# Input projection on the tensor engine: placement of the first RMS-norm sum among the opening weight units, and the loop over units 1 to 5

A Trainium2 kernel in raw Bass, reviewed for correctness before it was run.

## The reference

~~~python
import jax, jax.numpy as jnp
from jax import lax
import numpy as np
D_MODEL = 2048
BATCH = 1
SEQ = 512
DEPTH = 1
D_PLE = 256
RMS_EPS = 1e-6
POOL_WINDOWS = (2, 4, 8, 16)
N_POOL_GROUPS = 4
POOL_GROUP_DIM = 128
D_POOL = N_POOL_GROUPS * POOL_GROUP_DIM
N_HEADS = 12
QK_NOPE_DIM = 128
QK_ROPE_DIM = 64
QK_HEAD_DIM = QK_NOPE_DIM + QK_ROPE_DIM
V_HEAD_DIM = 128
Q_LORA_RANK = 512
KV_LORA_RANK = 512
D_ATTN = N_HEADS * V_HEAD_DIM
ROPE_THETA = 10000.0
Q_BLOCK = 128
D_MIX = D_POOL + D_ATTN
D_IN = D_POOL + Q_LORA_RANK + KV_LORA_RANK + QK_ROPE_DIM
PEER_HEADS = 8
PEER_N_KEYS = 128
PEER_N_EXPERTS = PEER_N_KEYS * PEER_N_KEYS
PEER_TOPK = 16
PEER_HALF_DIM = 128
PEER_QUERY_DIM = 2 * PEER_HALF_DIM
PEER_TOKEN_CHUNK = 128
PEER_V_SCALE = 0.5
kernel_name = "hymba_pool_mla_peer_block"
def rmsnorm(x, g):
    xf = x.astype(jnp.float32)
    y = xf * lax.rsqrt(jnp.mean(xf * xf, axis=-1, keepdims=True) + RMS_EPS)
    return (y * g.astype(jnp.float32)).astype(x.dtype)
def rope_tables(positions):
    inv_freq = ROPE_THETA ** (-jnp.arange(0, QK_ROPE_DIM, 2, dtype=jnp.float32) / QK_ROPE_DIM)
    ang = positions.astype(jnp.float32)[..., None] * inv_freq
    return jnp.cos(ang), jnp.sin(ang)
def apply_rope(x, cos, sin):
    half = x.shape[-1] // 2
    x1, x2 = x[..., :half], x[..., half:]
    c = cos.astype(x.dtype)
    s = sin.astype(x.dtype)
    return jnp.concatenate([x1 * c - x2 * s, x2 * c + x1 * s], axis=-1)
def pool_mixer(xp, pool_w, pool_scale):
    b, s, _ = xp.shape
    xg = xp.astype(jnp.float32).reshape(b, s, N_POOL_GROUPS, POOL_GROUP_DIM)
    csum = jnp.cumsum(xg, axis=1)
    t = jnp.arange(s)
    outs = []
    for gi, w in enumerate(POOL_WINDOWS):
        c = csum[:, :, gi]
        lag = jnp.pad(c[:, :s - w], ((0, 0), (w, 0), (0, 0)))
        cnt = jnp.minimum(t + 1, w).astype(jnp.float32)[None, :, None]
        outs.append((c - lag) / cnt - xg[:, :, gi])
    pooled = jnp.stack(outs, axis=2).astype(xp.dtype)
    mixed = jnp.einsum('bsgc,gcd->bsgd', pooled, pool_w).reshape(b, s, D_POOL)
    return mixed * pool_scale
def mla_attention(q_c, kv_c, k_r, q_norm_g, w_uq, kv_norm_g, w_ukv, cos, sin):
    b, s, _ = q_c.shape
    q = (rmsnorm(q_c, q_norm_g) @ w_uq).reshape(b, s, N_HEADS, QK_HEAD_DIM)
    q_nope = q[..., :QK_NOPE_DIM]
    q_rope = apply_rope(q[..., QK_NOPE_DIM:], cos[:, :, None], sin[:, :, None])
    kv = (rmsnorm(kv_c, kv_norm_g) @ w_ukv).reshape(b, s, N_HEADS, QK_NOPE_DIM + V_HEAD_DIM)
    k_nope = kv[..., :QK_NOPE_DIM]
    v = kv[..., QK_NOPE_DIM:]
    k_rope = apply_rope(k_r, cos, sin)
    scale = QK_HEAD_DIM ** -0.5
    outs = []
    for qb in range(s // Q_BLOCK):
        q0 = qb * Q_BLOCK
        kend = q0 + Q_BLOCK
        sc = (jnp.einsum('bqhd,bkhd->bhqk', q_nope[:, q0:kend], k_nope[:, :kend])
              + jnp.einsum('bqhr,bkr->bhqk', q_rope[:, q0:kend], k_rope[:, :kend]))
        sc = sc.astype(jnp.float32) * scale
        causal = jnp.arange(kend)[None, :] <= (q0 + jnp.arange(Q_BLOCK))[:, None]
        sc = jnp.where(causal, sc, jnp.float32(-1e30))
        pr = jax.nn.softmax(sc, axis=-1).astype(v.dtype)
        outs.append(jnp.einsum('bhqk,bkhd->bqhd', pr, v[:, :kend]))
    o = jnp.concatenate(outs, axis=1)
    return o.reshape(b, s, D_ATTN)
def peer_ffn(xn, wq, sub_keys, u, v):
    b, s, d = xn.shape
    t = b * s
    xt = xn.reshape(t, d)
    q = (xt @ wq).reshape(t, PEER_HEADS, 2, PEER_HALF_DIM)
    sc = jnp.einsum('thpc,hpnc->thpn', q, sub_keys).astype(jnp.float32)
    top_v, top_i = lax.top_k(sc, PEER_TOPK)
    kk = PEER_TOPK * PEER_TOPK
    cand_v = (top_v[:, :, 0, :, None] + top_v[:, :, 1, None, :]).reshape(t, PEER_HEADS, kk)
    cand_id = (top_i[:, :, 0, :, None] * PEER_N_KEYS + top_i[:, :, 1, None, :]).reshape(t, PEER_HEADS, kk)
    best_v, best_pos = lax.top_k(cand_v, PEER_TOPK)
    expert = jnp.take_along_axis(cand_id, best_pos, axis=-1)
    gate = jax.nn.softmax(best_v, axis=-1).astype(xn.dtype)
    n_chunks = t // PEER_TOKEN_CHUNK
    def chunk_fn(args):
        xc, ec, gc = args
        hc = jnp.einsum('cd,chkd->chk', xc, u[ec])
        ac = gc * jax.nn.gelu(hc)
        return jnp.einsum('chk,chkd->cd', ac, v[ec])
    out = lax.map(chunk_fn, (
        xt.reshape(n_chunks, PEER_TOKEN_CHUNK, d),
        expert.reshape(n_chunks, PEER_TOKEN_CHUNK, PEER_HEADS, PEER_TOPK),
        gate.reshape(n_chunks, PEER_TOKEN_CHUNK, PEER_HEADS, PEER_TOPK)))
    return out.reshape(b, s, d)
def setup_inputs(seed: int = 0) -> dict:
    key = jax.random.key(seed)
    ks = jax.random.split(key, 24)
    f32 = jnp.float32
    nrm = lambda k, shape, sc: jax.random.normal(k, shape, f32) * sc
    gain = lambda k, shape: 1.0 + 0.02 * jax.random.normal(k, shape, f32)
    L = DEPTH
    return {
        "x": jax.random.normal(ks[0], (BATCH, SEQ, D_MODEL), f32),
        "p": jax.random.normal(ks[1], (DEPTH, BATCH, SEQ, D_PLE), f32),
        "positions": jnp.broadcast_to(jnp.arange(SEQ, dtype=jnp.int32), (BATCH, SEQ)),
        "mix_norm_g": gain(ks[2], (L, D_MODEL)),
        "w_in": nrm(ks[3], (L, D_MODEL, D_IN), D_MODEL ** -0.5),
        "pool_w": nrm(ks[4], (L, N_POOL_GROUPS, POOL_GROUP_DIM, POOL_GROUP_DIM), POOL_GROUP_DIM ** -0.5),
        "pool_scale": gain(ks[5], (L, D_POOL)),
        "q_norm_g": gain(ks[6], (L, Q_LORA_RANK)),
        "w_uq": nrm(ks[7], (L, Q_LORA_RANK, N_HEADS * QK_HEAD_DIM), Q_LORA_RANK ** -0.5),
        "kv_norm_g": gain(ks[8], (L, KV_LORA_RANK)),
        "w_ukv": nrm(ks[9], (L, KV_LORA_RANK, N_HEADS * (QK_NOPE_DIM + V_HEAD_DIM)), KV_LORA_RANK ** -0.5),
        "w_o": nrm(ks[10], (L, D_MIX, D_MODEL), D_MIX ** -0.5),
        "ffn_norm_g": gain(ks[11], (L, D_MODEL)),
        "peer_wq": nrm(ks[12], (L, D_MODEL, PEER_HEADS * PEER_QUERY_DIM), D_MODEL ** -0.5),
        "peer_sub_keys": nrm(ks[13], (L, PEER_HEADS, 2, PEER_N_KEYS, PEER_HALF_DIM), PEER_HALF_DIM ** -0.5),
        "peer_u": nrm(ks[14], (L, PEER_N_EXPERTS, D_MODEL), D_MODEL ** -0.5),
        "peer_v": nrm(ks[15], (L, PEER_N_EXPERTS, D_MODEL), PEER_V_SCALE),
        "ple_norm_g": gain(ks[16], (L, D_MODEL)),
        "ple_w_gate": nrm(ks[17], (L, D_MODEL, D_MODEL), D_MODEL ** -0.5),
        "ple_w_proj": nrm(ks[18], (L, D_PLE, D_MODEL), D_PLE ** -0.5),
        "final_norm_g": gain(ks[19], (D_MODEL,)),
    }
def reference(x, p, positions, mix_norm_g, w_in, pool_w, pool_scale, q_norm_g, w_uq,
              kv_norm_g, w_ukv, w_o, ffn_norm_g, peer_wq, peer_sub_keys, peer_u, peer_v,
              ple_norm_g, ple_w_gate, ple_w_proj, final_norm_g):
    cos, sin = rope_tables(positions)
    h = x
    o1 = D_POOL
    o2 = o1 + Q_LORA_RANK
    o3 = o2 + KV_LORA_RANK
    for i in range(DEPTH):
        z = rmsnorm(h, mix_norm_g[i]) @ w_in[i]
        y_pool = pool_mixer(z[..., :o1], pool_w[i], pool_scale[i])
        y_attn = mla_attention(z[..., o1:o2], z[..., o2:o3], z[..., o3:],
                               q_norm_g[i], w_uq[i], kv_norm_g[i], w_ukv[i], cos, sin)
        h = h + jnp.concatenate([y_pool, y_attn], axis=-1) @ w_o[i]
        h = h + peer_ffn(rmsnorm(h, ffn_norm_g[i]), peer_wq[i], peer_sub_keys[i], peer_u[i], peer_v[i])
        gate = jax.nn.sigmoid(rmsnorm(h, ple_norm_g[i]) @ ple_w_gate[i])
        h = h + gate * (p[i] @ ple_w_proj[i])
    return rmsnorm(h, final_norm_g)
_drawn_inputs = setup_inputs
def setup_inputs(seed=0):
    import zlib
    import numpy as np
    out = dict(_drawn_inputs(seed))
    spreads = {}
    factors = {'pool_scale': 18.488,
     'q_norm_g': 5.738,
     'kv_norm_g': 4.477,
     'ple_norm_g': 64.0,
     'final_norm_g': 8.472,
     'ffn_norm_g': 5.907}
    for name, (base, spread) in spreads.items():
        noise = np.random.default_rng([zlib.crc32(name.encode()), seed]).standard_normal(out[name].shape)
        drawn = base * np.exp(spread * noise) if base else spread * noise
        out[name] = __import__('jax').numpy.asarray(drawn.astype(out[name].dtype))
    for name, factor in factors.items():
        out[name] = (out[name] * factor).astype(out[name].dtype)
    return out
~~~

## The kernel before

This version passed the check below.

Parts that the change does not touch are left out, as marked.

~~~python
from contextlib import ExitStack
import concourse.bass as bass
import numpy as np
from concourse import mybir
F32 = mybir.dt.float32
F32R = mybir.dt.float32r
BF16 = mybir.dt.bfloat16
U32 = mybir.dt.uint32
I32 = mybir.dt.int32
ALU = mybir.AluOpType
ACT = mybir.ActivationFunctionType
AX = mybir.AxisListType
P = 128
T = 512
D = 2048
DC = D // P
TC = T // P
EPS = 1e-6
HEADS = 12
LC = 512 // P
QK = 192
SCALE = QK ** -0.5
WINDOWS = (2, 4, 8, 16)
PH = 8
TOPK = 16
NK = 128
HK = PH * TOPK
D_PLE = 256
U_IN = 0
N_IN = 13
U_HEAD0 = U_IN + N_IN
HEAD_HALF = 6
U_V = U_HEAD0 + 1
N_V = HEADS // 4
U_HEAD = U_V + N_V - 1
U_WO = U_HEAD + HEADS
U_WQ = U_WO + DC
GROUP = 4
N_GROUPS = NK // GROUP
U_ALONE = U_WQ + 2 * PH + 2 * (PH - 1)
ALONE = 3
U_BLOCK = U_ALONE + ALONE
U_PEER = U_WQ + 2 * PH + N_GROUPS
PER_GROUP = 7
N_PEER = PER_GROUP * N_GROUPS
U_PROJ = U_PEER + N_PEER
U_GATE = U_PROJ + 2
N_UNITS = U_GATE + DC
C_IDENT, C_IOTA, C_MASK, C_DUP = 0, 128, 256, 384
C_GAIN = 512
G_MIX, G_FFN, G_PLE, G_FIN, G_Q, G_KV, G_POOL = (C_GAIN + o for o in (0, 16, 32, 48, 64, 68, 72))
N_GAIN = 76
TB = 32
N_TB = T // TB
OH = 8
def build_block(nc, x_t, p_t, positions, gains, consts, rope_cols, pool_inv, w_in, pool_w, w_head, w_v,
                w_o, w_q, keys, u_t, v, w_proj, w_gate, out_t):
    ctx = ExitStack()
    with ctx:
        base = (nc.sbuf_base + 63) // 64 * 64
        h_dram = nc.dram_tensor("spilled_scores", (N_GROUPS, P, T), F32, kind="Internal").ap()
        g_dram = nc.dram_tensor("gate_matrix", (N_TB, P, NK, TB), F32, kind="Internal").ap()
        def at(name, offset, shape, dtype=F32):
            return nc.alloc_sbuf_tensor_at(name, shape, dtype, offset=base + offset)
        K = 1024
# ... lines 66 to 69 left out
        h = at("h", h_at, [P, DC, T])
        x1_hi = at("x1_hi", one, [P, DC, T], F32R)
        v_all = at("v_all", one, [P, DC, T])
        x1_lo = at("x1_lo", one + 32 * K, [P, DC, T], F32R)
        x2_hi = at("x2_hi", two, [P, DC, T], F32R)
        x2_lo = at("x2_lo", two + 32 * K, [P, DC, T], F32R)
        ident = at("ident", rest, [P, P])
        iota = at("iota", rest + 512, [P, P])
        ones = at("ones", rest + K, [P, P])
        ident_b = at("ident_b", rest + K + 512, [P, P], BF16)
        mask_b = at("mask_b", rest + K + 768, [P, P], BF16)
# ... lines 81 to 91 left out
        sq_x = at("sq_x", two, [P, DC, T])
        x_acc = at("x_acc", two + 32 * K, [P, T])
        pos_i = at("pos_i", two + 34 * K, [P, T], I32)
        ang = at("ang", two + 36 * K, [P, T])
# ... lines 96 to 151 left out
        bank = [ctx.enter_context(nc.psum_tensor(f"bank{i}", [P, T], F32)) for i in range(8)]
        def sem(name):
            return ctx.enter_context(nc.semaphore(name))
# ... lines 155 to 164 left out
        sq_ready = sem("sq_ready")
        pool_step = sem("pool_step")
        win_step = sem("win_step")
        rope_step = sem("rope_step")
        rope_sin = sem("rope_sin")
        stat_sum, stat_var, stat_std, stat_inv = (sem(f"stat_{n}") for n in ("sum", "var", "std", "inv"))
        in_out = sem("in_out")
        lat_sq = sem("lat_sq")
# ... lines 173 to 196 left out
        y_hi = sem("y_hi")
        y_ready = sem("y_ready")
        h_ready = sem("h_ready")
        x2_hi_ready = sem("x2_hi_ready")
        x2_ready = sem("x2_ready")
        h_sq = sem("h_sq")
        acc_step = sem("acc_step")
        keys_in = sem("keys_in")
        q_ready = sem("q_ready")
        s_done = sem("s_done")
        s_ready = sem("s_ready")
        topk_step = sem("topk_step")
        pick_ready = sem("pick_ready")
        picked_ready = sem("picked_ready")
        gate_in = sem("gate_in")
        gate_exp = sem("gate_exp")
        spill_out = sem("spill_out")
        spill_stored = sem("spill_stored")
        h_in = [sem(f"h_in{i}") for i in range(2)]
        hk_turned = sem("hk_turned")
        hk_ready = sem("hk_ready")
        oh_i = sem("oh_i")
        oh_g = sem("oh_g")
        oh_j = sem("oh_j")
        g_done = sem("g_done")
        g_out = sem("g_out")
        g_stored = [sem(f"g_stored{i}") for i in range(2)]
        g_in = [sem(f"g_in{i}") for i in range(2)]
        e_scaled, e_gelu, e_gated, e_hi, e_ready = (
            sem(f"e_{n}") for n in ("scaled", "gelu", "gated", "hi", "ready"))
        v_done = sem("v_done")
        v_added = sem("v_added")
        p_in = sem("p_in")
        p_hi, p_ready = sem("p_hi"), sem("p_ready")
        x3_hi_ready, x3_ready, h3_sq = (sem(f"x3_{n}") for n in ("hi", "ready", "sq"))
        proj_done, act_proj_out, dve_proj_out = sem("proj_done"), sem("act_proj_out"), sem("dve_proj_out")
        gate_pre, gate_sig, gate_mul, h_end = (sem(f"gate_{n}") for n in ("pre", "sig", "mul", "end"))
        end_sq = sem("end_sq")
        fin_ready = sem("fin_ready")
        out_stored = sem("out_stored")
        PER_TOPK = 20
        ROPE_STEPS = 11
        ACC = DC + 1
        def a_slot(m, par):
            return m if m or not par else GROUP
        def head_block(j):
            return j if j < HEAD_HALF else j - HEAD_HALF + 8
        def chunk(tensor, n):
            if isinstance(n, int):
                return tensor[:, n, :]
            return tensor[:, bass.ds(n, 1), :].rearrange("p a t -> p (a t)")
        def peer_unit(g, k):
            return g * PER_GROUP + U_PEER + 1 + k
        def peer_slot(k, par):
            return (U_PEER + 1 + k + par) % 2
        ORDER = (1, 3, 2)
        def spilled(n):
            return n * GROUP + GROUP - 1
        block = ctx.enter_context(nc.Block())
        @block.sync
        def _(sp):
            def load_unit(u, halves, parts=(0, 1)):
                for s in parts:
                    if not isinstance(u, int) or u > 0:
                        sp.wait_ge(lo_ready, 2 * u - 1 + s)
                    dst, src = halves(s)
                    sp.dma_start(dst, src).then_inc(raw_loaded[s], 16)
            def packed(w, n):
                return lambda s: (raw[s][:, :, :], w[n, :, 8 * s:8 * s + 8, :])
            def v_part(g, quarter):
                vr = v.rearrange("(g m e) (q c) -> g q e m c", g=N_GROUPS, m=GROUP, q=4)
                return lambda s: (raw[s][:, :, :].rearrange("p (m c) e -> p m (c e)", m=2),
                                  vr[g, quarter, :, 2 * s:2 * s + 2, :])
            sp.dma_start(gain[:, :], gains).then_inc(small_in, 16)
            for i in range(4):
                if i < 2:
                    load_unit(0, packed(w_in, 0), parts=(i,))
                sp.dma_start(h[:, 4 * i:4 * i + 4, :], x_t[:, 4 * i:4 * i + 4, :]).then_inc(x_in[i], 16)
            sp.dma_start(ident[:, :], consts[:, C_IDENT:C_IDENT + P]).then_inc(const_in, 16)
            sp.dma_start(iota[:, :], consts[:, C_IOTA:C_IOTA + P]).then_inc(const_in, 16)
            sp.dma_start(mask_f[:, :], consts[:, C_MASK:C_MASK + P]).then_inc(const_in, 16)
            sp.dma_start(dup[:, :], consts[:, C_DUP:C_DUP + P]).then_inc(const_in, 16)
            sp.dma_start(rope_c[:, :], rope_cols).then_inc(const_in, 16)
            sp.dma_start(p_inv[:, :, :], pool_inv).then_inc(const_in, 16)
            sp.dma_start(pool_wt[:, :, :], pool_w).then_inc(const_in, 16)
            sp.dma_start(pos_i[:, :], positions.to_broadcast([P, T])).then_inc(const_in, 16)
            with sp.Fori(1, N_IN) as n:
                load_unit(n, packed(w_in, n))
            def head_w(n):
                return lambda s: (raw[s][:, 0:HEAD_HALF, :], w_head[n, :, HEAD_HALF * s:HEAD_HALF * (s + 1), :])
            load_unit(U_HEAD0, head_w(0))
            for n in range(N_V):
                load_unit(U_V + n, packed(w_v, n))
            load_unit(U_HEAD + 1, head_w(1))
            sp.wait_ge(pool_mixed, 4)
            for i in range(4):
                sp.dma_start(h[:, 4 * i:4 * i + 4, :], x_t[:, 4 * i:4 * i + 4, :]).then_inc(x_again, 16)
            with sp.Fori(2, HEADS) as n:
                load_unit(n + U_HEAD, head_w(n))
            with sp.Fori(0, DC) as n:
                load_unit(n + U_WO, packed(w_o, n))
            load_unit(U_WQ, packed(w_q, 0))
            sp.wait_ge(weights_used, U_WQ)
            sp.dma_start(k_all[:, :, :], keys).then_inc(keys_in, 16)
            load_unit(U_WQ + 1, packed(w_q, 1))
            with sp.Fori(1, PH) as i:
                for k in range(2):
                    load_unit(4 * i + U_WQ - 2 + 2 * k, packed(w_q, 2 * i + k))
                    load_unit(4 * i + U_WQ - 1 + 2 * k, packed(u_t, spilled(2 * i - 2 + k)))
            for n in range(ALONE + 2):
                load_unit(U_ALONE + n, packed(u_t, spilled(2 * (PH - 1) + n)))
            def store_block(b, s):
                sp.wait_ge(g_out, (TB // OH) * 2 * (b + 1))
                sp.dma_start(g_dram[b], g_blk[s][:, :, :]).then_inc(g_stored[s], 16)
            with sp.Fori(0, N_TB // 2 - 2) as b2:
                for s in range(2):
                    load_unit(2 * b2 + s + U_BLOCK + 2, packed(u_t, spilled(2 * b2 + s + 2 * PH + 3)))
                    store_block(2 * b2 + s, s)
            load_unit(U_PEER - 1, packed(u_t, spilled(N_GROUPS - 1)))
            store_block(N_TB - 4, 0)
            for n in range(3):
                load_unit(U_PEER + n, packed(u_t, n))
                store_block(N_TB - 3 + n, (n + 1) % 2)
            for s in range(2):
                sp.wait_ge(g_stored[s], 16 * (N_TB // 2))
            sp.wait_ge(spill_stored, 16 * N_GROUPS)
            def load_g(g, par):
                sp.dma_start(g_tile[par][:, :, :, :],
                             g_dram[:, :, bass.ds(g * GROUP, GROUP), :].rearrange("b j i t -> j b i t")
                             ).then_inc(g_in[par], 16)
                sp.dma_start(h_pre[par][:, :], h_dram[g]).then_inc(h_in[par], 16)
            def peer_group(g, par, first=False, last=False):
                if not first:
                    for m in range(1, GROUP - 1):
                        load_unit(peer_unit(g, m - 1), packed(u_t, g * GROUP + m))
                if first:
                    load_unit(peer_unit(g, 2), packed(u_t, (g + 1) * GROUP))
                    load_g(g + 1, 1 - par)
                elif not last:
                    sp.wait_ge(e_gated, GROUP * g)
                    load_g(g + 1, 1 - par)
                    load_unit(peer_unit(g, 2), packed(u_t, (g + 1) * GROUP))
                for q in range(4):
                    load_unit(peer_unit(g, 3 + q - (1 if last else 0)), v_part(g, q))
            load_g(0, 0)
            peer_group(0, 0, first=True)
            sp.dma_start(pt[:, :, :], p_t).then_inc(p_in, 16)
            peer_group(1, 1)
            with sp.Fori(1, N_GROUPS // 2 - 1) as g2:
                peer_group(2 * g2, 0)
                peer_group(2 * g2 + 1, 1)
            peer_group(N_GROUPS - 2, 0)
            peer_group(N_GROUPS - 1, 1, last=True)
            for n in range(2):
                load_unit(U_PROJ + n, packed(w_proj, n))
            with sp.Fori(0, DC) as n:
                load_unit(n + U_GATE, packed(w_gate, n))
            for i in range(DC // 2):
                sp.wait_ge(fin_ready, 2 * i + 2)
                sp.dma_start(out_t[:, 2 * i:2 * i + 2, :], proj[:, 2 * i:2 * i + 2, :]).then_inc(out_stored, 16)
            sp.wait_ge(out_stored, 16 * (DC // 2))
        @block.tensor
        def _(pe):
            def passes(out, blk, slot, m_hi, m_lo, first, last):
                pe.matmul(out, w_hi[slot][:, blk, :], m_hi, start=first, stop=False)
                pe.matmul(out, w_hi[slot][:, blk, :], m_lo, start=False, stop=False)
                return pe.matmul(out, w_lo[slot][:, blk, :], m_hi, start=False, stop=last)
            def half_in(u, s):
                pe.wait_ge(lo_ready, 2 * u + 1 + s)
            def unit(u, slot, out, x_hi, x_lo, before=None, quarter_done=None):
                for b in range(16):
                    if b % 8 == 0:
                        half_in(u, b // 8)
                    if before:
                        before(b)
                    mm = passes(out[:, :], b, slot, x_hi[:, b, :], x_lo[:, b, :], b == 0, b == 15)
                    if b == 15:
                        mm.then_inc(weights_used, 1)
                    if quarter_done and b % 4 == 3:
                        quarter_done(b // 4)
            def in_unit(u, slot):
                if not isinstance(u, int) or u >= 2:
                    pe.wait_ge(in_out, u - 1)
                unit(u, slot, bank[slot], x1_hi, x1_lo)
            unit(0, 0, bank[0], x1_hi, x1_lo, before=lambda b: pe.wait_ge(x1_ready, b + 1))
            pe.wait_ge(pool_step, DC - 1)
            pe.matmul(bank[7][:, :], ones[:, :], x_acc[:, :], start=True, stop=True).then_inc(stat_sum, 1)
            with pe.Fori(0, 2) as i:
                in_unit(2 * i + 1, 1)
                in_unit(2 * i + 2, 0)
            in_unit(5, 1)
            def latent_sum(i):
                pe.wait_ge(lat_sq, i + 1)
                pe.wait_ge(stat_var, i + 1)
                for c in range(LC):
                    mm = pe.matmul(bank[7][:, :], ones[:, :], sq_l[:, c, :], start=(c == 0), stop=(c == LC - 1))
                mm.then_inc(stat_sum, 1)
            latent_sum(0)
            with pe.Fori(0, 2) as i:
                in_unit(2 * i + 6, 0)
                in_unit(2 * i + 7, 1)
            latent_sum(1)
            pe.wait_ge(key_turned, 1)
            pe.matmul(bank[6][:, :], dup[:, :], key_p[:, :], start=True, stop=True).then_inc(key_sum, 1)
            in_unit(10, 0)
            in_unit(11, 1)
            in_unit(12, 0)
            def project(part, u, slot, out, lat):
                for c in range(LC):
                    blk = head_block(LC * part + c)
                    if blk % 8 == 0:
                        half_in(u, blk // 8)
                    mm = passes(out[:, :], blk, slot, l_hi[lat][:, c, :], l_lo[lat][:, c, :], c == 0, c == LC - 1)
                mm.then_inc((q_done, r_done, weights_used)[part], 1)
            def scores(hd):
                pe.wait_ge(act_proj, 2 * hd + 2)
                pe.wait_ge(dve_proj, hd + 1)
                for t in range(TC):
                    n = (t + 1) * P
                    ts = slice(t * P, n)
                    out = bank[2 + t]
                    pe.matmul(out[:, 0:n], q_n[:, ts], k_n[:, 0:n], start=True, stop=False)
                    pe.matmul(out[:, 0:n], q_r[:, ts], key_r[:, 0:n], start=False, stop=False)
                    pe.matmul(out[:, ts], ident_b[:, :], mask_b[:, :], start=False, stop=True)\
                      .then_inc(scores_done, 1)
            def turn_probs(hd, t):
                pe.wait_ge(prob_ready, 4 * hd + t + 1)
                if t == 0:
                    pe.wait_ge(y_ready, hd + 4)
                elif t >= 2:
                    pe.wait_ge(dve_turned if t == 2 else act_turned, 2 * hd + 1)
                out = bank[6 + t % 2]
                for c in range(t + 1):
                    mm = pe.transpose(out[:, c * P:(c + 1) * P], prob[:, t * (t + 1) // 2 + c, :], ident[:, :])
                mm.then_inc(turned, 1)
            def mix_head(hd, par):
                pe.wait_ge(dve_turned, 2 * hd + 2)
                pe.wait_ge(act_turned, 2 * hd + 2)
                pe.wait_ge(v_copied, hd + 1)
                for c in range(TC):
                    mm = pe.matmul(bank[6][:, c * P:T], v_h[par][:, c, :], prob_t[:, c, c * P:T],
                                   start=(c == 0), stop=(c == TC - 1))
                mm.then_inc(mixed, 1)
            def head(hd, slot, par):
                u = hd + U_HEAD
                pe.wait_ge(act_proj, 2 * hd)
                project(0, u, slot, bank[0], 0)
                pe.wait_ge(dve_proj, hd)
                project(1, u, slot, bank[1], 0)
                turn_probs(hd - 1, 0)
                turn_probs(hd - 1, 1)
                pe.wait_ge(act_proj, 2 * hd + 1)
                project(2, u, slot, bank[0], 1)
                turn_probs(hd - 1, 2)
                turn_probs(hd - 1, 3)
                scores(hd)
                mix_head(hd - 1, par)
            pe.wait_ge(lat_ready, 2 * LC)
            pe.wait_ge(in_out, N_IN)
            project(0, U_HEAD0, U_HEAD0 % 2, bank[0], 0)
            project(1, U_HEAD0, U_HEAD0 % 2, bank[1], 0)
            pe.wait_ge(act_proj, 1)
            project(2, U_HEAD0, U_HEAD0 % 2, bank[0], 1)
            pe.wait_ge(key_ready, 1)
            def values(n):
                slot = (U_V + n) % 2
                for t in range(TC):
                    ts = slice(t * P, (t + 1) * P)
                    if n == N_V - 1 and t < 2:
                        pe.wait_ge(y_ready, 3 + t)
                    elif 4 * n + t >= 2:
                        pe.wait_ge(v_out, 4 * n + t - 1)
                    out = bank[6 + t % 2][:, :]
                    for c in range(LC):
                        if t == 0 and c % 2 == 0:
                            half_in(U_V + n, c // 2)
                        hi_c, lo_c = (w[slot][:, 4 * c:4 * c + 4, :].rearrange("p h d -> p (h d)") for w in (w_hi, w_lo))
                        pe.matmul(out, l_hi[1][:, c, ts], hi_c, start=(c == 0), stop=False)
                        pe.matmul(out, l_hi[1][:, c, ts], lo_c, start=False, stop=False)
                        mm = pe.matmul(out, l_lo[1][:, c, ts], hi_c, start=False, stop=(c == LC - 1))
                    mm.then_inc(v_made if t < TC - 1 else weights_used, 1)
            for n in range(N_V - 1):
                values(n)
            for g in range(4):
                pe.wait_ge(pooled, g + 1)
                if g < 2:
                    pe.wait_ge(v_out, 4 * (N_V - 1) - 1 + g)
                else:
                    pe.wait_ge(y_ready, g - 1)
                pe.matmul(bank[6 + g % 2][:, :], pool_wt[:, g, :], z[:, 9 + g, :], start=True, stop=True)\
                  .then_inc(pool_mixed, 1)
            values(N_V - 1)
            scores(0)
            with pe.Fori(0, (HEADS - 2) // 2) as i:
                for k in range(2):
                    head(2 * i + 1 + k, (U_HEAD + 1 + k) % 2, k)
            head(HEADS - 1, (U_HEAD + HEADS - 1) % 2, 0)
            def last_head(b):
                if b == 8:
                    for t in range(TC):
                        turn_probs(HEADS - 1, t)
                if b == 13:
                    mix_head(HEADS - 1, 1)
                pe.wait_ge(y_ready, b + 1)
            pe.wait_ge(act_proj, 2 * HEADS)
            pe.wait_ge(dve_proj, HEADS)
            unit(U_WO, U_WO % 2, bank[0], x1_hi, x1_lo, before=last_head)
            unit(U_WO + 1, (U_WO + 1) % 2, bank[1], x1_hi, x1_lo)
            with pe.Fori(1, DC // 2) as i:
                for k in range(2):
                    pe.wait_ge(h_ready, 2 * i + k - 1)
                    unit(2 * i + k + U_WO, (U_WO + k) % 2, bank[k], x1_hi, x1_lo)
            def key_scores(n, k):
                pe.wait_ge(q_ready, n + 1)
                for t in range(TC):
                    mm = pe.matmul(bank[2 + k][:, t * P:(t + 1) * P], q_f[k][:, t * P:(t + 1) * P],
                                   chunk(k_all, n), start=True, stop=True)
                mm.then_inc(s_done, 1)
            pe.wait_ge(x2_ready, DC)
            unit(U_WQ, U_WQ % 2, bank[0], x2_hi, x2_lo)
            pe.wait_ge(acc_step, ACC)
            pe.matmul(bank[7][:, :], ones[:, :], acc[:, :], start=True, stop=True).then_inc(stat_sum, 1)
            unit(U_WQ + 1, (U_WQ + 1) % 2, bank[1], x2_hi, x2_lo)
            pe.wait_ge(keys_in, 16)
            key_scores(0, 0)
            def spill(n, k, u, slot, quarter_done=None):
                if not isinstance(n, int) or n >= 2:
                    pe.wait_ge(spill_out, n - 1)
                unit(u, slot, bank[4 + k], x2_hi, x2_lo, quarter_done=quarter_done)
            def query_head(hd):
                for k in range(2):
                    n = 2 * hd + k
                    pe.wait_ge(q_ready, n - 1)
                    unit(4 * hd + U_WQ - 2 + 2 * k, U_WQ % 2, bank[k], x2_hi, x2_lo)
                    if not isinstance(n, int) or n > 2:
                        pe.wait_ge(s_ready, n - 2)
                    key_scores(n - 1, (k + 1) % 2)
                    spill(n - 2, k, 4 * hd + U_WQ - 1 + 2 * k, (U_WQ + 1) % 2)
            query_head(1)
            with pe.Fori(2, PH) as hd:
                query_head(hd)
            pe.wait_ge(s_ready, 2 * PH - 2)
            key_scores(2 * PH - 1, 1)
            for e in range(ALONE):
                spill(2 * (PH - 1) + e, e % 2, U_ALONE + e, (U_ALONE + e) % 2)
            pe.wait_ge(topk_step, PER_TOPK * PH)
            pe.wait_ge(s_ready, 2 * PH)
            for i in range(3):
                for t in range(TC):
                    mm = pe.transpose(bank[i][:, t * P:(t + 1) * P],
                                      sel[i][:, t, :, :].rearrange("p h k -> p (h k)"), ident[:, :])
                mm.then_inc(hk_turned, 1)
            def g_group(q, s, first=False):
                pe.wait_ge(oh_g, q + 1)
                pe.wait_ge(oh_j, q + 1)
                for half in range(2):
                    out = bank[6 + half]
                    if not first:
                        pe.wait_ge(g_out, 2 * q - 1 + half)
                    for t in range(4):
                        o = 4 * half + t
                        mm = pe.matmul(out[:, t * P:(t + 1) * P], one_j[s][:, o, :], one_g[s][:, o, :],
                                       start=True, stop=True)
                    mm.then_inc(g_done, 1)
            def g_block(b, k):
                n = b + 2 * (PH - 1) + ALONE
                spill(n, (ALONE + k) % 2, b + U_BLOCK, (U_BLOCK + k) % 2, quarter_done=groups(b))
            def groups(b):
                return lambda e: g_group(b * (TB // OH) + e, e % 2, first=isinstance(b, int) and b == 0 and e == 0)
            g_block(0, 0)
            g_block(1, 1)
            with pe.Fori(1, N_TB // 2 - 1) as b2:
                for k in range(2):
                    g_block(2 * b2 + k, k)
            g_block(N_TB - 2, 0)
            unit(U_PEER, U_PEER % 2, bank[0], x2_hi, x2_lo, quarter_done=groups(N_TB - 1))
            def first_product(u, slot, b, scaled):
                if scaled is not None:
                    pe.wait_ge(e_scaled, scaled)
                unit(u, slot, bank[b], x2_hi, x2_lo)
            def second_product(g, par, q, u, slot, first=False):
                if q == 0:
# ... lines 579 to 589 left out
            def peer_group(g, par, first=False, last=False):
# ... lines 591 to 593 left out
                for q in range(4):
                    k = 3 + q - (1 if last else 0)
                    second_product(g, par, q, peer_unit(g, k), peer_slot(k, par), first)
            peer_group(0, 0, first=True)
            peer_group(1, 1)
            with pe.Fori(1, N_GROUPS // 2 - 1) as g2:
                peer_group(2 * g2, 0)
                peer_group(2 * g2 + 1, 1)
            peer_group(N_GROUPS - 2, 0)
            peer_group(N_GROUPS - 1, 1, last=True)
            pe.wait_ge(p_ready, 2)
            for n in range(DC):
# ... lines 606 to 617 left out
            pe.wait_ge(dve_proj_out, DC // 2)
            unit(U_GATE, U_GATE % 2, bank[0], x2_hi, x2_lo)
            pe.wait_ge(acc_step, 2 * ACC)
            pe.matmul(bank[7][:, :], ones[:, :], acc[:, :], start=True, stop=True).then_inc(stat_sum, 1)
            unit(U_GATE + 1, (U_GATE + 1) % 2, bank[1], x2_hi, x2_lo)
            with pe.Fori(1, DC // 2) as i:
                for k in range(2):
                    pe.wait_ge(gate_pre, 2 * i + k - 1)
                    unit(2 * i + k + U_GATE, (U_GATE + k) % 2, bank[k], x2_hi, x2_lo)
            pe.wait_ge(acc_step, 3 * ACC)
            pe.matmul(bank[7][:, :], ones[:, :], acc[:, :], start=True, stop=True).then_inc(stat_sum, 1)
        @block.scalar
        def _(act):
# ... lines 631 to 643 left out
            for i in range(4):
# ... lines 645 to 647 left out
                for c in range(4 * i, 4 * i + 4):
                    act.activation(x1_hi[:, c, :], h[:, c, :], ACT.Copy, scale=gain[:, c:c + 1])\
                       .then_inc(x1_hi_ready, 1)
                if i == 3:
# ... lines 652 to 704 left out
            def head(hd, slot, n=HEAD_HALF):
# ... lines 706 to 711 left out
                head_exp(hd)
                head_mixed(hd - 1, chunk(x1_hi, hd + 3))
            hi(U_V, U_V % 2)
            head_q(0)
# ... lines 716 to 718 left out
            for g in range(4):
                act.wait_ge(pool_mixed, g + 1)
                act.activation(x1_hi[:, g, :], bank[6 + g % 2][:, :], ACT.Copy,
                               scale=gain[:, G_POOL - C_GAIN + g:G_POOL - C_GAIN + g + 1]).then_inc(pool_hi, 1)
            hi(U_HEAD + 1, (U_HEAD + 1) % 2, n=HEAD_HALF)
# ... lines 724 to 729 left out
            head_turned(HEADS - 1, 3)
            head_mixed(HEADS - 1, x1_hi[:, HEADS + 3, :])
            def residual_out(n, k):
                hi(n + U_WO + 1, (U_WO + 1 + k) % 2)
# ... lines 734 to 852 left out
            for s in range(2):
                act.wait_ge(g_stored[s], 16 * (N_TB // 2))
            peer_group(0, 0, first=True)
            act.wait_ge(p_in, 16)
            for c in range(2):
# ... lines 858 to 862 left out
            peer_group(N_GROUPS - 2, 0)
            peer_group(N_GROUPS - 1, 1, last=True)
            hi(U_PROJ + 1, (U_PROJ + 1) % 2)
            for n in range(0, DC, 2):
# ... lines 867 to 871 left out
            std(4, rinv)
            def gate_out(n, k, more=True):
                if more:
                    hi(n + U_GATE + 1, (U_GATE + 1 + k) % 2)
# ... lines 876 to 890 left out
        def _(dve):
# ... lines 892 to 897 left out
            def inverse(k, buf, n):
                dve.wait_ge(stat_sum, k + 1)
                dve.tensor_scalar(buf[:, :], bank[7][:, :], 1.0 / n, EPS, ALU.mult, ALU.add).then_inc(stat_var, 1)
                dve.wait_ge(stat_std, k + 1)
                dve.reciprocal(buf[:, :], buf[:, :]).then_inc(stat_inv, 1)
                dve.wait_ge(stat_inv, k + 1)
            dve.memset(ones[:, :], 1.0).then_inc(consts_done, 1)
            for c in range(DC):
                if c % 4 == 0 and c < 8:
                    lo(0, 0, halves=(c // 4,))
                dve.wait_ge(x1_hi_ready, c + 1)
                dve.scalar_tensor_tensor(x1_lo[:, c, :], h[:, c, :], gain[:, c:c + 1],
                                         x1_hi[:, c, :].bitcast(F32), ALU.mult, ALU.subtract).then_inc(x1_ready, 1)
            lo(1, 1)
            dve.wait_ge(const_in, 16 * 8)
# ... lines 913 to 989 left out
            def head_mixed(hd, n):
                dve.wait_ge(y_hi, hd + 1)
                dve.tensor_tensor(chunk(x1_lo, n), bank[6][:, :], chunk(x1_hi, n).bitcast(F32), ALU.subtract)\
                   .then_inc(y_ready, 1)
            def head_softmax(hd):
                for t in range(TC):
                    dve.wait_ge(scores_done, 4 * hd + t + 1)
                    dve.tensor_reduce(neg_max[:, t:t + 1], bank[2 + t][:, 0:(t + 1) * P], AX.X, ALU.max, negate=True)\
                       .then_inc(neg_ready, 1)
                dve.wait_ge(exp_ready, 4 * hd + 4)
# ... lines 1000 to 1010 left out
            for g in range(4):
                dve.wait_ge(pool_hi, g + 1)
                dve.scalar_tensor_tensor(x1_lo[:, g, :], bank[6 + g % 2][:, :],
                                         gain[:, G_POOL - C_GAIN + g:G_POOL - C_GAIN + g + 1],
                                         x1_hi[:, g, :].bitcast(F32), ALU.mult, ALU.subtract).then_inc(y_ready, 1)
            lo(U_HEAD + 1, (U_HEAD + 1) % 2, n=HEAD_HALF)
            values_out(N_V - 1)
# ... lines 1018 to 1067 left out
            LOWEST = -3.0e38
            def top16(step, values, index, src, cut, n):
                for t in range(TC):
                    ins = dve.max(values[:, t, 0:8], src[:, t, 0:n])
                step(ins, max_next=True)
                for t in range(TC):
                    dve.max_index(index[:, t, 0:8], values[:, t, 0:8], src[:, t, 0:n])
                    ins = dve.match_replace(cut[:, t, 0:n], values[:, t, 0:8], src[:, t, 0:n], LOWEST)
                step(ins, max_next=True)
                for t in range(TC):
                    ins = dve.max(values[:, t, 8:16], cut[:, t, 0:n])
                step(ins, max_next=True)
                for t in range(TC):
                    ins = dve.max_index(index[:, t, 8:16], values[:, t, 8:16], cut[:, t, 0:n])
# ... lines 1082 to 1086 left out
            def best_pairs(step):
                step(dve.tensor_tensor(cand[:, :, :, :],
                                       t_v[0][:, :, :].unsqueeze(3).to_broadcast([P, TC, TOPK, TOPK]),
                                       t_v[1][:, :, :].unsqueeze(2).to_broadcast([P, TC, TOPK, TOPK]), ALU.add),
                     max_next=True)
                top16(step, b_v, b_pos, cand[:, :, :, :].rearrange("p t a b -> p t (a b)"), cand_cut, TOPK * TOPK)
            def keys_and_gates(step, hd):
# ... lines 1094 to 1155 left out
            def g_block(b, s, first=False):
                for e in range(TB // OH):
                    one_hots((TB // OH) * b + e, e % 2, first=first and e < 2)
                    if e in (1, 2):
                        lo(b + U_BLOCK + 1, (U_BLOCK + 1 + s) % 2, halves=(e - 1,))
            g_block(0, 0, first=True)
            g_block(1, 1)
            with dve.Fori(1, N_TB // 2) as b2:
# ... lines 1164 to 1228 left out
            acc_clear(1)
            peer_group(0, 0, 0, first=True)
            for c in range(2):
                dve.wait_ge(p_hi, c + 1)
# ... lines 1233 to 1238 left out
            peer_group(N_GROUPS - 2, N_GROUPS // 2 - 1, 0)
            peer_group(N_GROUPS - 1, N_GROUPS // 2 - 1, 1, last=True)
            lo(U_PROJ + 1, (U_PROJ + 1) % 2)
            for n in range(1, DC, 2):
# ... lines 1243 to 1251 left out
            acc_clear(2)
            def gate_out(n, k, more=True):
                if more:
                    lo(n + U_GATE + 1, (U_GATE + 1 + k) % 2)
# ... lines 1256 to 1273 left out
        def _(pool):
            for c in range(1, DC):
                pool.wait_ge(sq_ready, c + 1)
                if c > 1:
                    pool.wait_ge(pool_step, c - 1)
                pool.tensor_tensor(x_acc[:, :], sq_x[:, 0, :] if c == 1 else x_acc[:, :], sq_x[:, c, :], ALU.add)\
                    .then_inc(pool_step, 1)
            steps = [0]
            def win_do(ins):
# ... lines 1283 to 1326 left out
            def gated(q, s, first=False):
# ... lines 1328 to 1330 left out
                pool.tensor_tensor(one_g[s][:, :, :], one_i[s][:, :, :],
                                   hk_t[2][:, bass.ds(OH * q, OH)].unsqueeze(2).to_broadcast([P, OH, NK]), ALU.mult)\
                    .then_inc(oh_g, 1)
            gated(0, 0, first=True)
            gated(1, 1, first=True)
            with pool.Fori(1, T // OH // 2) as q2:
                for s in range(2):
# ... lines 1338 to 1354 left out
def _rope_columns():
    freq = np.float32(10000.0) ** (-np.arange(0, 64, 2, dtype=np.float32) / np.float32(64))
    phase = np.repeat(np.array([np.pi / 2, np.pi / 2, np.pi, 0.0]), 32)
    return np.stack([np.tile(freq, 4), phase], 1).astype(np.float32)
# ... lines 1359 to 1361 left out
def kernel(x, p, positions, mix_norm_g, w_in, pool_w, pool_scale, q_norm_g, w_uq, kv_norm_g, w_ukv, w_o,
# ... lines 1363 to 1395 left out
    aps = {n: nc.dram_tensor(f"in_{n}", v.shape, mybir.dt.from_np(v.dtype), kind="ExternalInput").ap()
           for n, v in arrays.items()}
    out = nc.dram_tensor("out_t", (P, DC, T), F32, kind="ExternalOutput").ap()
# ... lines 1399 to 1402 left out
~~~

## The change

The tensor engine used to stop after input unit 0 until the Pool engine had finished adding the squares of x, and only then started unit 1. The change starts unit 1 at once and issues the ones-matmul that sums the squares half way through that unit, using the existing `quarter_done` hook. Pool's chain of adds then overlaps with the first half of unit 1. Unit 1 is peeled out of the loop, and the loop is rewritten to cover units 2 to 5.

~~~diff
--- before.py
+++ after.py
@@ -378,14 +378,16 @@
                 if not isinstance(u, int) or u >= 2:
                     pe.wait_ge(in_out, u - 1)
                 unit(u, slot, bank[slot], x1_hi, x1_lo)
             unit(0, 0, bank[0], x1_hi, x1_lo, before=lambda b: pe.wait_ge(x1_ready, b + 1))
-            pe.wait_ge(pool_step, DC - 1)
-            pe.matmul(bank[7][:, :], ones[:, :], x_acc[:, :], start=True, stop=True).then_inc(stat_sum, 1)
-            with pe.Fori(0, 2) as i:
+            def x_sum(quarter):
+                if quarter == 1:
+                    pe.wait_ge(pool_step, DC - 1)
+                    pe.matmul(bank[7][:, :], ones[:, :], x_acc[:, :], start=True, stop=True).then_inc(stat_sum, 1)
+            unit(1, 1, bank[1], x1_hi, x1_lo, quarter_done=x_sum)
+            with pe.Fori(1, 3) as i:
+                in_unit(2 * i, 0)
                 in_unit(2 * i + 1, 1)
-                in_unit(2 * i + 2, 0)
-            in_unit(5, 1)
             def latent_sum(i):
                 pe.wait_ge(lat_sq, i + 1)
                 pe.wait_ge(stat_var, i + 1)
                 for c in range(LC):
~~~

## The check

The check is the build for the chip, then a run in the instruction-level simulator with its race detector on. The run must end, and the outputs must be finite and agree with the reference within bounds. The ways it can end:

A. it passes
B. a data race: two accesses to the same memory (SBUF, PSUM or DRAM) that nothing orders, a PSUM bank conflict among them
C. a semaphore race: a wait that different increments can meet, or an increment or clear that is not ordered with a wait and can change what the wait sees
D. deadlock or hang: instructions wait on each other for ever, whether the build finds the cycle, the simulator stops, or the run times out
E. NaN or inf turns up in an output or on the way
F. wrong values: finite, but they differ from the reference by more than the check allows
G. a read of memory that was never written or still holds another tile's data, or an access out of bounds
H. the build refuses the kernel: no space, an operand or instruction that the hardware rules do not allow, or a check of the builder such as low-precision accumulation
I. the chip stops the program with an error

## The review, before the run

**Deadlock around the moved wait (riskiest).** `stat_sum` now comes after `half_in(1, 0)`, which waits for `lo_ready >= 3`. That would be a cycle if `lo_ready` 3 needed `stat_sum`.
- The vector engine issues `lo(1, 1)` straight after the `x1_lo` loop, before any call of `inverse`. `inverse` is the visible waiter on `stat_sum`.
- `lo(1, 1)` needs the scalar engine's rounded half of unit 1. If that stood behind `std` for statistic 0, it would need `stat_var` from `inverse`, which follows `lo(1, 1)`. The earlier version would then have hung too, and it passed.
- The load of unit 1 waits only for `lo_ready` 1 and 2, which come from `lo(0, 0, ...)` inside the `x1_lo` loop.
- `pool_step` 15 needs `sq_ready` and Pool's own steps. The old order reached it before any matmul of unit 1, so it cannot depend on unit 1's matmuls.
- After the sum, `half_in(1, 1)` waits for `lo_ready >= 4`, supplied by the same `lo(1, 1)`.

No cycle is found.

**Order seen by other engines.** The tensor engine's increments were `weights_used` 1, `stat_sum` 1, `weights_used` 2. They still are: unit 1 increments only at `b == 15`, and `x_sum` fires after `b == 7`. Any engine that inferred "x_acc has been read" from `stat_sum` or from `weights_used >= 2` still may. So reuse of the region at `two` that holds `sq_x` and `x_acc` is ordered as before.

**PSUM.** Unit 1 holds an open accumulation in `bank[1]` while the sum runs with `start=True` in `bank[7]`. By the Trainium skill's PSUM page, such a start clears written-bits only in its own bank, so the partial sum in bank 1 survives. `g_group` already does the same through `quarter_done`, writing banks 6 and 7 during a spill into `bank[4 + k]`. Bank 7 has no earlier use, and `latent_sum(0)` still waits for `stat_var >= 1`. Bank 1 has its first use here, so dropping the `in_out` wait costs nothing; the old trip waited for `in_out >= 0`.

**Operands.**
- `x_acc`: the direct wait `pool_step >= DC - 1` = 15 matches Pool's 15 increments, c = 1 to 15.
- `ones`: the memset precedes the vector engine's `x1_ready` increments, all 16 of which unit 0 waits for.
- `x1_hi` and `x1_lo`: complete after unit 0's waits.
- `w_hi[1]` and `w_lo[1]`: guarded per half by `lo_ready` 3 and 4.

**Loop counts.** `Fori(1, 3)` gives i = 1, 2 and so units 2, 3, 4, 5 in slots 0, 1, 0, 1.

| unit | `in_out` wait | `lo_ready` waits |
|---|---|---|
| 2 | 1 | 5, 6 |
| 3 | 2 | 7, 8 |
| 4 | 3 | 9, 10 |
| 5 | 4 | 11, 12 |

These equal the old waits. With units 0 and 1 outside, six units are done before `latent_sum(0)`. Unit 6 then uses slot 0, so parity is kept. `2 * i` is a runtime expression, so `in_unit` takes its waiting branch, and `u - 1` is at least 1.

**First output.** Moving unit 0 out of bank 0 needs the inverse RMS if the scale is applied there. `stat_sum` is issued before the wait `in_out >= 1` of unit 2, so that chain closes.

**Semaphore races.** `stat_sum` and `weights_used` keep one producer here and the same number of increments. No semaphore is added or cleared.

**Build.** `unit` accepts `quarter_done`, and `x_sum` is defined before use. Expressions such as `2 * i - 1` occur in other loops. The static body count is unchanged at four units.

**Numerics.** Operands and the order within each accumulation are the same.

**Least trusted place:** `half_in(1, 0)` ahead of `stat_sum`, because the scalar engine's order of unit 1's rounding, the squares and `std` is not shown. The argument from the earlier version's pass closes it.

Chances: A 94%, B 1.5%, C 0.5%, D 2%, E 0.3%, F 0.7%, G 0.3%, H 0.5%, I 0.2%.

Forecast: A.

## The result

The version passed the check.

## Why

The run passed, so the points below explain why it holds. Only the new order was run here and only the old order is known to have passed before it. Each slip described is not run.

**The moved wait.** In the new order the tensor engine runs unit 0, waits `lo_ready` 3 for the first half of unit 1, issues blocks 0 to 7, waits `pool_step` 15, and only then increments `stat_sum`. This is safe only if nothing needed for `lo_ready` 3 waits for `stat_sum`.

On the vector engine, `lo(1, 1)` stands directly after the `x1_lo` loop, and the visible waiter, `dve.wait_ge(stat_sum, k + 1)` in `inverse`, is called later. If the scalar engine's rounding of unit 1 stood behind `stat_var`, it and the vector engine would wait on each other in both versions, and the earlier one passed. A direct wait on `stat_sum` ahead of that rounding could have been harmless before and would be a hang now. This pass excludes it.

In the other direction, the old order reached `pool_step` 15 before any matmul of unit 1. Pool's chain therefore cannot need unit 1's matmuls.

**One sum, not four.** `unit` calls `quarter_done(b // 4)` at blocks 3, 7, 11 and 15, with 0 to 3. The test `if quarter == 1:` lets one call through, so `stat_sum` still rises by one. Without it `stat_sum` would reach 4 in unit 1, and the later waits for 2 and more could be met before their sums existed.

**The open accumulation.** Unit 1 has its partial sum in `bank[1]` while the ones-matmul starts a group in `bank[7]`. The Trainium skill's PSUM page says that a starting matmul clears written-bits in its own bank only. Had the sum gone to `bank[1]`, that matmul, which writes the whole bank with `start=True`, would have overwritten the partial sum of the first eight blocks of unit 1.

**Order for other engines.** `weights_used` 1, `stat_sum` 1, `weights_used` 2 follow one another as before, because unit 1 increments `weights_used` only at block 15, after the sum. A waiter that takes `stat_sum` 1 or `weights_used` 2 as proof that `x_acc` was read keeps that proof.

**Units and slots.** `Fori(1, 3)` gives units 2, 3, 4, 5 in slots 0, 1, 0, 1, with `in_out` waits 1 to 4 as before. Keeping the old body's `2 * i + 1` and `2 * i + 2` with these bounds would have run units 3 to 6 and skipped unit 2. Unit 1 needs no `in_out` wait: it is the first use of `bank[1]`, and the old trip waited for `in_out >= 0`.

**Why unit 1 is a safe host.** It has no `in_out` wait. Unit 2 waits for `in_out >= 1` before its first matmul. If the drain of unit 0 needs the inverse RMS, a sum placed inside unit 2 would wait for itself. The drain code is left out, so that condition stays open.

**Not settled.** Nothing shown measures time, so whether the overlap shortens the kernel is unknown. Where the squares are made, and the scalar engine's order of rounding and `std`, are in code left out; the two passes exclude orders that would hang but do not fix the order.

## On a chip

The pass leaves open whether the overlap gains time on a chip, since no timing is shown. That the partial sum in bank 1 survives the start in bank 7 rests on the Trainium skill's PSUM page, which describes the clear as measured on trn2. No chip run is shown.

## The review in hindsight

The forecast was right. The deciding step was to place `lo(1, 1)` before `inverse` on the vector engine, and then to note that a dependence through `stat_var` "would then have hung too". That turned left-out scalar code into something the earlier pass could rule out. The count of `weights_used` and `stat_sum` increments, the table of units 2 to 5 and the bank comparison with `g_group` were also correct.

One closing claim was too wide. "The argument from the earlier version's pass closes it" holds for a path through `inverse`, but not for a direct wait on `stat_sum`. The old order raised `stat_sum` without waiting for `lo_ready` 3. A direct wait on `stat_sum` ahead of unit 1's rounding could therefore have passed before and would hang now. The earlier pass could not exclude that case; of the evidence shown, only the new run does.

The review also did not spell out that `quarter_done` is called four times in the unit and that the test on `quarter` is what keeps the increment single.

## What to carry to other kernels

When an increment is moved later in one engine's stream, list the waits that now stand before it and check that none of their producers needs that increment. A pass of the old order excludes only the cycles that the old order would also have had. When work is put inside an open PSUM accumulation, check that it does not start its group in the bank and quadrants of the open one, and that a hook called several times issues it only as often as the later waits count. When a trip is peeled off a loop, write out the unit, slot and wait value of every remaining trip.
